# A change to a kernel

A Trainium2 kernel in Tile. Each change is traced through the code before it is run; then its result is given, and at the end why.

## The inputs

From the reference program:

~~~python
D_MODEL = 1024
BATCH = 1
SEQ = 256
DEPTH = 2
HEAD_DIM = 64
D_MIX = D_MODEL
D_CONV = D_MIX // 4
D_SSM = D_MIX // 4
D_SB = D_MIX // 4
D_NSA = D_MIX - D_CONV - D_SSM - D_SB
CONV_WIDTH = 3
SSM_GROUP = 16
SSM_N_GROUPS = D_SSM // SSM_GROUP
SSM_STATE = 64
SSM_DT_MIN = 1e-3
SSM_DT_MAX = 1e-1
SSM_MAX_RE = -1e-4
SB_HEADS = D_SB // HEAD_DIM
NSA_HEADS = D_NSA // HEAD_DIM
NSA_KV_HEADS = 2
NSA_HPG = NSA_HEADS // NSA_KV_HEADS
CMP_LEN = 32
CMP_STRIDE = 16
CMP_HIDDEN = 4 * HEAD_DIM
SLC_BLOCK = 64
SLC_TOPK = 16
WINDOW = 512
FORCE_BONUS = 1e4
NEG_INF = -1e30
Q_BLOCK = 128
ROPE_THETA = 10000.0
RMS_EPS = 1e-6
D_FF = 7 * D_MODEL // 2
N_EXPERTS = 8
TOP_K = 2
N_DENSE = (DEPTH + 1) // 2
N_MOE = DEPTH // 2
N_CONV_COLS = 3 * D_CONV
N_SSM_COLS = D_SSM
N_SB_COLS = 3 * D_SB
N_NSA_KV_COLS = 6 * NSA_KV_HEADS * HEAD_DIM
N_NSA_COLS = D_NSA + N_NSA_KV_COLS + 3 * NSA_HEADS
N_IN = N_CONV_COLS + N_SSM_COLS + N_SB_COLS + N_NSA_COLS
~~~

The reference program's inputs, by name, type and shape:

~~~text
x: float32 [1, 256, 1024]
c: float32 [1, 1024]
positions: int32 [1, 256]
ada_w: float32 [2, 1024, 6144]
ada_b: float32 [2, 6144]
norm_mix_g: float32 [2, 1024]
norm_ffn_g: float32 [2, 1024]
w_in: float32 [2, 1024, 2828]
w_out: float32 [2, 1024, 1024]
conv_w: float32 [2, 3, 256]
ssm_lam_re: float32 [2, 16, 64]
ssm_lam_im: float32 [2, 16, 64]
ssm_b_re: float32 [2, 16, 64, 16]
ssm_b_im: float32 [2, 16, 64, 16]
ssm_c_re: float32 [2, 16, 16, 64]
ssm_c_im: float32 [2, 16, 16, 64]
ssm_d: float32 [2, 256]
ssm_log_dt: float32 [2, 16]
ssm_w_glu: float32 [2, 256, 256]
nsa_q_norm_g: float32 [2, 64]
nsa_k_norm_g: float32 [2, 64]
cmp_pos_k: float32 [2, 32, 64]
cmp_pos_v: float32 [2, 32, 64]
cmp_k_w1: float32 [2, 2048, 256]
cmp_k_w2: float32 [2, 256, 64]
cmp_v_w1: float32 [2, 2048, 256]
cmp_v_w2: float32 [2, 256, 64]
ffn_w_gate: float32 [1, 1024, 3584]
ffn_w_up: float32 [1, 1024, 3584]
ffn_w_down: float32 [1, 3584, 1024]
moe_router: float32 [1, 1024, 8]
moe_w_gate: float32 [1, 8, 1024, 3584]
moe_w_up: float32 [1, 8, 1024, 3584]
moe_w_down: float32 [1, 8, 3584, 1024]
~~~

## The kernel

This version passes the check below. Parts that the changes do not touch are left out, as marked.

~~~python
import math
from contextlib import ExitStack
import numpy as np
import concourse.bass as bass
import concourse.tile as tile
from concourse import mybir
from concourse._compat import with_exitstack
F32 = mybir.dt.float32
F32R = mybir.dt.float32r
I32 = mybir.dt.int32
AF = mybir.ActivationFunctionType
OP = mybir.AluOpType
AX = mybir.AxisListType
PSUM = bass.MemoryType.PSUM
T, D, E = 256, 1024, 8
KD = D // 128
NT = T // 128
CAP = 96
PI = math.pi
MAGIC = 12582912.0
C1 = 6.28125
C2 = 2.0 * math.pi - 6.28125
INV_FREQ = [
# ... lines 24 to 31 left out
def _fields(spec):
    off, out = 0, {}
    for n, w in spec:
        out[n] = (off, w)
        off += w
    return out, off
SP, NSP = _fields([("gmix", 8), ("gffn", 8), ("bcol", 48), ("conv", 6), ("d8", 8), ("posk", 16), ("posv", 16),
                   ("qg", 64), ("kg", 64), ("gatew", 96), ("bre", 128), ("bim", 128), ("cre", 128), ("cim", 128),
                   ("kw2", 128), ("vw2", 128), ("wglu", 512), ("router", 256)])
CS, NCS = _fields([("ident", 128), ("tri", 128), ("negtri", 128), ("caus", 128), ("cmpadd", 32), ("cmpmul", 32),
                   ("iota", 128), ("invf", 32), ("tie", 64), ("j", 64), ("sel4", 4), ("hm", 4), ("sel8", 8)])
def consts():
    c = np.zeros((128, NCS), np.float32)
    p = np.arange(128)[:, None]
    f = np.arange(128)[None, :]
    def put(n, v):
        o, w = CS[n]
        c[:, o:o + w] = v
    put("ident", p == f)
    put("tri", p < f)
    put("negtri", -(p >= f).astype(np.float32))
    put("caus", np.where(f <= p, 0.0, -1e30))
    t = np.concatenate([p, p + 128], 1)[:, :, None]
    n = np.arange(16)[None, None, :]
    ok = (16 * n + 31 <= t) & (n < 15)
    put("cmpadd", np.where(ok, 0.0, -1e30).reshape(128, 32))
    put("cmpmul", ok.reshape(128, 32))
    put("iota", np.broadcast_to(f, (128, 128)))
    put("invf", np.asarray(INV_FREQ, np.float32)[None, :])
    e = np.arange(8)
    put("tie", (e[None, :] < e[:, None]).astype(np.float32).reshape(1, 64))
    put("j", np.arange(64)[None, :])
    put("sel8", p % 32 == np.arange(8)[None, :])
    put("hm", p // 16 == np.arange(4)[None, :])
    put("sel4", p == 32 * np.arange(4)[None, :])
    return c
def lay_out(I):
    g = {k: np.ascontiguousarray(v) for k, v in I.items()}
    o = {}
    o["x"] = np.ascontiguousarray(g["x"].reshape(T, KD, 128).transpose(2, 1, 0))
    o["cc"] = np.ascontiguousarray(g["c"].reshape(KD, 128).T)
    pos = g["positions"].reshape(T)
    n = np.minimum(16 * np.arange(16) + 31, T - 1)
    o["pos"] = np.ascontiguousarray(np.stack([pos[:128], pos[128:], pos[np.tile(n, 8)]], 1))
# ... lines 76 to 78 left out
    gt = np.concatenate([2816 + h * 3 + np.arange(3) for h in hp])
    perm = np.concatenate([np.arange(768, 1024), kv[0], kv[1], nq, kv[2], kv[4], np.arange(1536, 1792), kv[3], kv[5],
                           np.arange(1024, 1536), np.arange(256, 768), np.arange(0, 256)])
    o["w_in"] = blocks(g["w_in"][:, :, perm])
    o["s5p"] = np.ascontiguousarray(np.stack([
        np.stack([state_cols(g["ssm_lam_re"][l]), state_cols(g["ssm_lam_im"][l]),
                  state_cols(np.broadcast_to(g["ssm_log_dt"][l][:, None], (16, 64)))], 1)
        for l in range(2)], 1))
    sp = []
    for l in range(2):
        f = {}
        f["gmix"] = g["norm_mix_g"][l].reshape(KD, 128).T
        f["gffn"] = g["norm_ffn_g"][l].reshape(KD, 128).T
        f["bcol"] = g["ada_b"][l].reshape(48, 128).T
        f["conv"] = g["conv_w"][l].reshape(3, 2, 128).transpose(2, 1, 0).reshape(128, 6)
        f["d8"] = np.tile(g["ssm_d"][l].reshape(8, 32).T, (4, 1))
        f["posk"] = g["cmp_pos_k"][l].reshape(16, 128).T
        f["posv"] = g["cmp_pos_v"][l].reshape(16, 128).T
        f["qg"] = np.broadcast_to(g["nsa_q_norm_g"][l], (128, 64))
        f["kg"] = np.broadcast_to(g["nsa_k_norm_g"][l], (128, 64))
        f["gatew"] = g["w_in"][l][:, gt].reshape(KD, 128, 12).transpose(1, 0, 2).reshape(128, 96)
        for a, b in (("bre", "ssm_b_re"), ("bim", "ssm_b_im")):
            f[a] = g[b][l].reshape(8, 128, 16).transpose(1, 0, 2).reshape(128, 128)
        for a, b in (("cre", "ssm_c_re"), ("cim", "ssm_c_im")):
            f[a] = g[b][l].transpose(0, 2, 1).reshape(8, 128, 16).transpose(1, 0, 2).reshape(128, 128)
        f["kw2"] = g["cmp_k_w2"][l].reshape(2, 128, 64).transpose(1, 0, 2).reshape(128, 128)
        f["vw2"] = g["cmp_v_w2"][l].reshape(2, 128, 64).transpose(1, 0, 2).reshape(128, 128)
        f["wglu"] = g["ssm_w_glu"][l].reshape(2, 128, 256).transpose(1, 0, 2).reshape(128, 512)
        rw = np.zeros((128, KD, 32), np.float32)
        rw[:, :, :E] = g["moe_router"][0].reshape(KD, 128, E).transpose(1, 0, 2)
        f["router"] = rw.reshape(128, 256)
        sp.append(np.concatenate([np.asarray(f[n], np.float32) for n in SP], 1))
    o["sp"] = np.ascontiguousarray(np.stack(sp))
    ada = g["ada_w"].reshape(2, 4, 2, 128, 6, D).transpose(0, 4, 1, 3, 2, 5)
    o["ada_w"] = ada.reshape(2, 6, 4, 128, 2 * D)
    for hf in range(2):
        h = ada[0, :2, ..., hf * 512:hf * 512 + 512]
        o["ada_w"][0, hf] = h.transpose(1, 2, 3, 0, 4).reshape(4, 128, 2 * D)
    for n in ("w_out", "ffn_w_down", "moe_w_down"):
        o[n] = rows(g[n].reshape(-1, D), 2, D)
    for n in ("cmp_k_w1", "cmp_v_w1"):
        o[n] = rows(g[n].reshape(-1, 256), 8, 256)
    for n in ("moe_w_gate", "moe_w_up"):
        o[n] = np.ascontiguousarray(g[n][0].reshape(E, 2, 4, 128, 7, 512).transpose(0, 4, 1, 3, 2, 5))
    o["ffn_w_gate"], o["ffn_w_up"] = blocks(g["ffn_w_gate"]), blocks(g["ffn_w_up"])
    o["cst"] = consts()
    return o
def blocks(w):
    n = w.shape[0]
    return np.ascontiguousarray(w.reshape(n, KD, 128, -1, 256).transpose(0, 3, 2, 1, 4))
def rows(w, k, n):
    return np.ascontiguousarray(w.reshape(-1, k, 128, n).transpose(0, 2, 1, 3))
def state_cols(a):
    return np.ascontiguousarray(a).reshape(8, 128).T
RAW, WH, WL, NS2 = 9, 4, 3, 11
NB, NA, PREP, AT = 4, 2, 2, 12
@with_exitstack
def trunk(ctx: ExitStack, tc: tile.TileContext, I, out):
    nc = tc.nc
    V, S, G, PE = nc.vector, nc.scalar, nc.gpsimd, nc.tensor
    sb = ctx.enter_context(tc.tile_pool(name="sb", bufs=1))
    ps = ctx.enter_context(tc.tile_pool(name="ps", bufs=1, space=PSUM))
    cnt = [0]
    NPS = {"ps": 2, "acc": 6}
    def nm(n):
        cnt[0] += 1
        return f"{n}_{cnt[0]}"
    def st(shape, tag, bufs=1, dt=F32):
        return sb.tile(shape, dt, tag=tag, bufs=bufs, name=nm(tag))
    def s2(shape, dt=F32):
        return st(shape, "s2", NS2, dt)
    def bank(tag="acc"):
        return ps.tile([128, 512], F32, tag=tag, bufs=NPS[tag], name=nm(tag))
    def ts(o, a, s1, s2=None, op0=OP.mult, op1=None, eng=None):
        if s2 is None:
            (eng or V).tensor_scalar(o, a, s1, None, op0=op0)
        else:
            (eng or V).tensor_scalar(o, a, s1, s2, op0=op0, op1=op1)
    def tt(o, a, b, op=OP.mult):
        return V.tensor_tensor(o, a, b, op=op)
    def stt(o, a, s, b, op0=OP.mult, op1=OP.add):
        return V.scalar_tensor_tensor(o, a, s, b, op0=op0, op1=op1)
    def act(o, a, f, **k):
        S.activation(o, a, f, **k)
    cc = st([128, KD], "cc")
    nc.sync.dma_start(cc, I["cc"])
# ... lines 165 to 174 left out
    def C(n):
        o, w = CS[n]
        return cst[:, o:o + w]
    ident = C("ident")
    sps = {}
    NSA = SP["bcol"][0] + SP["bcol"][1]
    def load_sp(l):
        sps[l] = st([128, 2048], "sp")[:, :NSP - NSA]
        nc.sync.dma_start(sps[l], I["sp"][l, :, NSA:])
    def P(l, n, lo=0, hi=None):
        o, w = SP[n]
        s_, o = (spa[:, l], o) if o < NSA else (sps[l], o - NSA)
        return s_[:, o + lo:o + (w if hi is None else hi)]
    ones = st([128, 1], "ones")
    V.memset(ones, 1.0)
# ... lines 190 to 195 left out
    mix = st([128, 2048], "mix")
    KEPT, _ = _fields([("KT", 1024), ("s5_bb", 256), ("kcn", 128), ("sc", 128), ("rc", 96), ("rs", 96), ("hk", 64), ("s5_LP", 160), ("s5_cf", 32)])
    def kept(n, *shape):
        o, w = KEPT[n]
        names = " ".join("abcd"[:len(shape)])
        return mix[:, o:o + w].rearrange(f"p ({names}) -> p {names}", **dict(zip("abcd", shape)))
    spare = []
    def raw():
        if not spare:
            return st([128, 2048], "raw", RAW)
        spare.append(spare.pop(0))
        return st([128, 2048], spare[-1], RAW if spare[-1] == "raw" else 1)
    def load(src, a, b):
        r = raw()
        v = r[:, :a * b].rearrange("p (a b) -> p a b", a=a)
        nc.sync.dma_start(v, src)
        return v
    def split(v):
        shp = list(v.shape)
        n = shp[1] * shp[2]
        hi = st([128, 1024], "wh", WH, F32R)
        lo = st([128, 1024], "wl", WL, F32R)
        h = hi[:, :n].rearrange("p (a b) -> p a b", a=shp[1])
        w = lo[:, :n].rearrange("p (a b) -> p a b", a=shp[1])
        act(h, v, AF.Copy)
        tt(w, v, h.bitcast(F32), OP.subtract)
        return h, w
    def stream(src):
        a, b = src.shape[1], src.shape[2]
        v = load(src, a, b)
        step = max(1, 1024 // b)
        for k0 in range(0, a, step):
            h, w = split(v[:, k0:k0 + step])
            for k in range(step):
                yield k0 + k, h[:, k], w[:, k]
    def mm3(o, lh, ll, rh, rl, start, stop):
        PE.matmul(o, lh, rh, start=start, stop=False, skip_group_check=True)
        PE.matmul(o, lh, rl, start=False, stop=False, skip_group_check=True)
        return PE.matmul(o, ll, rh, start=False, stop=stop, skip_group_check=True)
    cond = st([128, KD], "cond")
    act(cond, cc, AF.Silu)
    mod = {}
    def run(*gens):
        for g in gens:
            for _ in g:
                pass
    def drive(main, sides):
        for _ in main:
            for g in list(sides):
                if next(g, 0) == 0:
                    sides.remove(g)
        while sides:
            for g in list(sides):
                if next(g, 0) == 0:
                    sides.remove(g)
    def ada_col(l, j, tag):
        accs = s2([128, 512]), s2([128, 512])
        for h in range(4):
            v = ada_load(l, j, h)
            for k in range(2):
                c = h * 2 + k
                for q in range(2):
                    w = v[:, k, q * 512:(q + 1) * 512]
                    if c:
                        stt(accs[q], w, cond[:, c:c + 1], accs[q])
                    else:
                        ts(accs[q], w, cond[:, :1])
            yield
        p = bank()
        for q in range(4):
            PE.matmul(p[32 * q:32 * q + 32, :256], ones.to_broadcast([128, 32]), accs[q // 2][:, (q % 2) * 256:(q % 2 + 1) * 256],
                      start=True, stop=True, skip_group_check=True)
        turn_row(l, j, tag, p)
        yield
    early = {}
    def ada_load(l, j, h):
        return load(I["ada_w"][l, j, h].rearrange("p (k f) -> p k f", k=2), 2, D)
    def turn_row(l, j, tag, p):
        r = s2([128, 2, 128])
        act(r.rearrange("p a b -> p (a b)"), p[:, :256], AF.Copy)
        for h in range(2):
            PE.matmul(p[:, 256 + h * 4:260 + h * 4], r[:, h], C("sel4"), start=True, stop=True, skip_group_check=True)
        m = mod[l, j] = st([128, KD], tag, 2 if tag == "c_gf" else 1)
        tt(m.rearrange("p (q h) -> p h q", h=2), p[:, 256:264].rearrange("p (h q) -> p h q", h=2),
           P(l, "bcol", j * 8, j * 8 + 8).rearrange("p (q h) -> p h q", h=2), OP.add)
    def ada_pe(l, j, tag):
        p = bank("ps" if (l, j) in early else "acc")
        for h in range(4):
            v = early[l, j][h] if (l, j) in early else ada_load(l, j, h)
            for k in range(2):
                for q in range(4):
                    PE.matmul(p[32 * q:32 * q + 32, :256], cond[:, h * 2 + k:h * 2 + k + 1].to_broadcast([128, 32]), v[:, k, q * 256:(q + 1) * 256],
                              start=(h == 0 and k == 0), stop=(h == 3 and k == 1), skip_group_check=True)
            yield
        turn_row(l, j, tag, p)
        yield
    def ada_half(l, hf):
        if not hf:
            mod[l, 0], mod[l, 1] = st([128, KD], "c_sh"), st([128, KD], "c_sc")
        p = bank()
        for h in range(4):
            v = load(I["ada_w"][l, hf, h].rearrange("p (k f) -> p k f", k=2), 2, D).rearrange("p k (j f) -> p k j f", j=2)
            for k in range(2):
                for q in range(4):
                    PE.matmul(p[32 * q:32 * q + 32, :256], cond[:, h * 2 + k:h * 2 + k + 1].to_broadcast([128, 32]),
                              v[:, k, q // 2, (q % 2) * 256:(q % 2 + 1) * 256],
                              start=(h == 0 and k == 0), stop=(h == 3 and k == 1), skip_group_check=True)
        r = s2([128, 2, 128])
        act(r.rearrange("p a b -> p (a b)"), p[:, :256], AF.Copy)
        for h in range(2):
            PE.matmul(p[:, 256 + h * 4:260 + h * 4], r[:, h], C("sel4"), start=True, stop=True, skip_group_check=True)
        for j in range(2):
            c = hf * 4
# ... lines 309 to 311 left out
    def row_of(col):
        r = []
        for h in range(2):
            dg = s2([128, 512])
            tt(dg.rearrange("p (c n) -> p c n", c=4), ident[:, None, :].to_broadcast([128, 4, 128]),
               col[:, h * 4:h * 4 + 4, None].to_broadcast([128, 4, 128]))
            p = bank()
            PE.matmul(p, ones.to_broadcast([128, 128]), dg, start=True, stop=True)
            q = s2([128, 512])
            act(q, p, AF.Copy)
            r.append(q)
        return r
    def reduce2pi(r, a, n):
        ts(n, a, 1.0 / (2 * PI), MAGIC, OP.mult, OP.add)
        ts(n, n, MAGIC, None, OP.subtract)
        stt(r, n, -C1, a)
        stt(r, n, -C2, r)
        ts(r, r, PI, -PI, OP.min, OP.max)
    def sincos(s, c, r, n):
        stt(n, r, -1.0, r, OP.mult, OP.max)
        act(s, r, AF.Sin)
        act(c, n, AF.Sin, scale=-1.0, bias=hpi[:, :1])
    s5w = {}
    def s5_prep(l):
# ... lines 336 to 340 left out
        RT = s2([128, 8, 64])
# ... lines 342 to 347 left out
        cr, ci = cf[:, l, 0, :, None].to_broadcast(v16), cf[:, l, 1, :, None].to_broadcast(v16)
        for q, (a, b) in enumerate(((br, cr), (bi, ci), (bi, cr), (br, ci))):
            tt(tmp[q][:, 0], a, b)
        tt(bb[:, 0], tmp[0][:, 0], tmp[1][:, 0], OP.subtract)
# ... lines 352 to 385 left out
        BT = st([128, 2, 8, 128], "xt", 2)
# ... lines 387 to 398 left out
        KT = kept("KT", 8, 128)
# ... lines 400 to 411 left out
    def rstd(src_ss, n, width, scale):
        ms = st([128, n], "ms", 2)
        pn = src_ss.shape[0]
        m = ms[:pn, :width]
        ts(m, src_ss, scale, 1e-6, OP.mult, OP.add)
        G.tensor_tensor(m, m, mhalf[:pn, :width], op=OP.pow)
        return ms
    def scales(between=None):
        p = bank()
        for k2 in range(KD // 2):
# ... lines 422 to 430 left out
        pt = tokens(p, "sel8", 1)
# ... lines 432 to 438 left out
    def tokens(p, sel, n):
        w = st([128, T], "k1", 3)
        act(w, p[:, :T], AF.Copy)
        pt = bank()
        for t in range(NT):
            newest[:] = [PE.matmul(pt[:, t * n:t * n + n], w[:, t * 128:(t + 1) * 128], C(sel)[:, :n], start=True, stop=True)]
        return pt
    def gain(l, which, scale, lo=0, hi=KD):
        gs = st([128, KD], "gs", 2)
        ts(gs[:, lo:hi], scale[:, lo:hi], 1.0, None, OP.add)
        tt(gs[:, lo:hi], gs[:, lo:hi], P(l, which, lo, hi))
        return gs
    def gained(gs, lo=0, hi=KD):
        u = {}
        for k2 in range(lo // 2, hi // 2):
            u[k2] = s2([128, 2, T])
            for kk in range(2):
                k = 2 * k2 + kk
                ts(u[k2][:, kk], x[:, k], gs[:, k:k + 1])
        return u
    def norm(l, which, shift, scale, old=None, lo=0, hi=KD):
        gs = gain(l, which, scale, lo, hi)
        rB, ah, al = old or (scales()[0], st([128, KD, T], "ah", 1, F32R), st([128, KD, T], "al", 1, F32R))
        u = gained(gs, lo, hi)
        for k2 in range(lo // 2, hi // 2):
            tt(u[k2], u[k2], rB[:, None, :].to_broadcast([128, 2, T]))
            for kk in range(2):
                k = 2 * k2 + kk
                act(ah[:, k], u[k2][:, kk], AF.Identity, bias=shift[:, k:k + 1])
                last = stt(al[:, k], u[k2][:, kk], shift[:, k:k + 1], ah[:, k].bitcast(F32), OP.add, OP.subtract)
        return rB, ah, al, last.ins
    def hop(n, l):
        for _ in range(1 + PAUSE.get((n, l), 0)):
            yield
    PAUSE = {('stick0', 0): 1, ('s52', 1): 3, ('compress4', 1): 6, ('rope_norm0', 1): 2, ('s51', 1): 4, ('stick3', 1): 4, ('compress3', 1): 3, ('sparse5', 0): 2, ('compress0', 0): 1, ('s58', 0): 4, ('compress4', 0): 3, ('conv_v0', 0): 1, ('extra0', 0): 2, ('s51', 0): 1, ('rope_norm1', 0): 4, ('rope0', 0): 4, ('gates0', 0): 7, ('s57', 0): 1, ('sparse1', 0): 1}
    ORDER = (6, 7, 4, 5, 8, 9, 10)
    def mixer(l, ah, al, extra=(), second=None, ahead=None):
# ... lines 476 to 478 left out
        def put_y(k, full):
            act(yh[:, k], full, AF.Copy)
            tt(yl[:, k], full, yh[:, k].bitcast(F32), OP.subtract)
        def prod(c, token, lo=0, hi=KD, tag="ps"):
            if not lo:
                bk[c] = bank(tag)
# ... lines 485 to 495 left out
        bk = {}
        R = {}
# ... lines 498 to 516 left out
        def s5():
            cT, sT, RT, Cs, BT, KT = s5w[l]
            U = s2([128, 8, 64])
# ... lines 520 to 529 left out
            W = [bank(), bank()]
# ... lines 531 to 534 left out
            W = [w.rearrange("p (i j) -> p i j", i=8) for w in W]
# ... lines 536 to 547 left out
            H = [s2([128, 8, 64]) for _ in range(2)]
# ... lines 549 to 606 left out
        def compress():
# ... lines 608 to 657 left out
            yield
        def rope_norm(dst, src, tabs, g, tmp):
            pn, n = src.shape[0], src.shape[1]
            xg, m1, m2 = tmp
# ... lines 662 to 691 left out
        def evac(c, name, scale, eng):
            R[name] = s2([128, 2, T])
            if eng == "act":
                act(fl(R[name]), bk[c], AF.Copy, scale=scale)
            else:
                V.tensor_copy(fl(R[name]), bk[c])
            yield
        def diag(a):
            d = a.rearrange("p (b n) -> p b n", b=3)[:, ::2]
            G.affine_select(d, d, pattern=[[0, 2], [1, 128]], base=0, channel_multiplier=-1, compare_op=OP.is_gt, fill=0.0)
# ... lines 702 to 736 left out
        def sticks():
            po = bank()
            gens = [stick(h, po) for h in range(4)]
            live = []
            while gens or live:
                if gens and len(live) < 2:
                    live.append(gens.pop(0))
                for g in list(live):
                    if next(g, 0) == 0:
                        live.remove(g)
                yield
# ... lines 748 to 796 left out
        def head(o, pov, pcT):
# ... lines 798 to 827 left out
            for j in range(2):
# ... lines 829 to 836 left out
                else:
                    V.tensor_copy(pTs, pT[:, :384])
                probs.append(pTs)
                yield
            PE.matmul(od, vc[:, o], pcT, start=True, stop=False, skip_group_check=True)
            for j in range(2):
                v = slice(j * 128 + g * 64, j * 128 + g * 64 + 64)
                pTs = probs[2 + j]
                PE.matmul(od, nv[:, 0, v], pTs[:, :256], start=False, stop=False, skip_group_check=True)
                PE.matmul(od[:, 128:], nv[:, 1, v], pTs[:, 256:384], start=False, stop=(j == 1), skip_group_check=True)
            yield
        def conv_v():
            R["cv"] = []
            for c in range(2):
                cv = st([128, T + 2], "cv", 2)
                V.memset(cv[:, 0:2], 0.0)
                tt(cv[:, 2:], bk[9][:, c * T:(c + 1) * T], R["gc"][:, c])
                R["cv"].append(cv)
            yield from hop("conv_v0", l)
            yv = R["yv"] = s2([128, 2, T])
            for c in range(2):
                w = lambda i: P(l, "conv", c * 3 + i, c * 3 + i + 1)
                cv = R["cv"][c]
                ts(yv[:, c], cv[:, 2:], w(2))
# ... lines 861 to 863 left out
        def conv_y():
            yv = R["yv"]
            tt(fl(yv), bk[10], fl(yv))
            for c in range(2):
                put_y(c, yv[:, c])
            yield
        sides = []
        def main():
            lo = [0] * 4
            if second:
                steps = second()
                for c in range(NB):
                    if c == NA:
                        next(steps)
                    run(prod(c, c > 1, 0, 4, "ps" if c < 2 else "acc"))
                    lo[c] = 4
                run(steps)
            yield from prod(0, False, lo[0])
            sides.append(gates())
            sides.append(s5())
            yield from prod(1, False, lo[1])
            sides.append(compress())
            yield from prod(2, True, lo[2])
            sides.append(rope(2, "qT", "qg"))
            yield from prod(3, True, lo[3])
            sides.append(rope(3, "kT", "kg"))
            did = set()
            for c in ORDER:
                yield from prod(c, c in (4, 5))
                did.add(c)
                if c in EV:
                    run(evac(c, *EV[c]))
                if c in (4, 6, 7) and did >= {4, 6, 7}:
                    sides.append(sticks())
                if c == 5:
                    sides.append(sparse())
                if c in (8, 9) and did >= {8, 9}:
                    sides.append(conv_v())
                if c == 10:
                    sides.append(conv_y())
        EV = {6: ("sq", 0.125, "act"), 7: ("sk", 1.0, "dve"), 4: ("sv", 1.0, "act"), 5: ("nv", 1.0, "act"),
              8: ("gc", 1.0, "act")}
        for g in extra:
            sides.append(g)
        drive(main(), sides)
        ahead()
        acc = [bank() for _ in range(4)]
        order = (2, 0, 1, 3)
        for n, k2 in enumerate(order):
            for kk, h, w in stream(I["w_out"][4 * l + k2]):
                k = k2 * 2 + kk
                product_T(acc, h, w, yh[:, k], yl[:, k], n == 0 and kk == 0, n == 3 and kk == 1)
        return acc
    def product_T(acc, h, w, rh, rl, start, stop):
        for c in range(KD):
            d = slice(c * 128, c * 128 + 128)
            mm3(acc[c // 2][:, (c % 2) * T:(c % 2 + 1) * T], h[:, d], w[:, d], rh, rl, start and c % 2 == 0, stop)
    def residual(acc, gate):
        for c in range(KD):
            i = stt(x[:, c], acc[c // 2][:, (c % 2) * T:(c % 2 + 1) * T], gate[:, c:c + 1], x[:, c])
    def ffn(l, ah, al, extra, ahead):
        acc = [bank() for _ in range(4)]
        wg, wu = I["ffn_w_gate"][0], I["ffn_w_up"][0]
        pend = []
        def down():
            k0, hh, hl = pend.pop(0)
            for c, h, w in stream(I["ffn_w_down"][k0 // 2]):
                k = k0 + c
                product_T(acc, h, w, hh[:, c * T:(c + 1) * T], hl[:, c * T:(c + 1) * T], k == 0, k == 27)
        def main():
            for f2 in range(14):
                if f2 == AT:
                    ahead()
                bk = []
                for src in (wg, wu):
                    p = bank("ps")
                    for k, h, w in stream(src[f2]):
                        for c in range(2):
                            cs = slice(c * 128, c * 128 + 128)
                            mm3(p[:, c * T:(c + 1) * T], h[:, cs], w[:, cs], ah[:, k], al[:, k], k == 0 and c == 0,
                                k == KD - 1)
                    bk.append(p)
                    yield
                sg = s2([128, 2 * T])
                act(sg, bk[0], AF.Silu)
                tt(sg, bk[1], sg)
                hh = s2([128, 2 * T], F32R)
                hl = s2([128, 2 * T], F32R)
                act(hh, sg, AF.Copy)
                tt(hl, sg, hh.bitcast(F32), OP.subtract)
                if pend:
                    down()
                    yield
                pend.append((f2 * 2, hh, hl))
            down()
            yield
        drive(main(), [extra])
        return acc
    def router(l, shift, scale):
# ... lines 963 to 969 left out
        dg = st([32, E], "dg8")
        ts(dg, ident[:32, :E], p[:32, :1])
        PE.matmul(p[:, 8:16], ones[:32].to_broadcast([32, 128]), dg, start=True, stop=True)
        shR = st([128, E], "shR")
        V.tensor_copy(shR, p[:, 8:16])
        routing.append((gs, gsR, shR))
        yield
    routing = []
    def moe(l, shift, fill):
        gs, gsR, shR = routing[0]
        pl = bank()
        for k in range(KD):
            q = 32 * (k % 4)
            PE.matmul(pl[q:q + 32, :T], gsR[:, k], x[:, k], start=k < 4, stop=k > 3, skip_group_check=True)
        part = [pl]
        rB, r = scales(lambda: part.append(tokens(pl, "sel8", 8)))
        pl = part[1]
        lg = st([128, NT, E], "lg")
# ... lines 988 to 991 left out
        y = st([128, NT, D], "yB")
        def turned(src, t, q):
            p = bank()
            for c in range(4):
                PE.transpose(p[:, c * 128:(c + 1) * 128], src[:, q * 4 + c, t * 128:(t + 1) * 128], ident)
            return p
        ee = [128, NT, E, E]
# ... lines 999 to 1017 left out
        pp = bank()
        PE.matmul(pp[:, :16], C("tri"), sel.rearrange("p t e -> p (t e)"), start=True, stop=False, skip_group_check=True)
        PE.matmul(pp[:, 8:16], ones.to_broadcast([128, 128]), sel[:, 0], start=False, stop=True, skip_group_check=True)
        sl = st([128, NT, E], "sl")
        stt(sl, pp[:, :16].rearrange("p (t e) -> p t e", t=NT), 1.0, sel, OP.add, OP.mult)
        ts(sl, sl, -1.0, None, OP.add)
        aT = st([128, KD, T], "xt", 2)
        for k2 in range(KD // 2):
            u = s2([128, 2, T])
            tt(u, x[:, 2 * k2:2 * k2 + 2], rB[:, None, :].to_broadcast([128, 2, T]))
            for kk in range(2):
                k = 2 * k2 + kk
                if kk:
                    act(aT[:, k], u[:, kk], AF.Identity, scale=gs[:, k:k + 1], bias=shift[:, k:k + 1])
                else:
                    ts(aT[:, k], u[:, kk], gs[:, k:k + 1], shift[:, k:k + 1], OP.mult, OP.add)
        for q in range(2):
            d = slice(q * 512, q * 512 + 512)
            for t in range(NT):
                p = turned(aT, t, q)
                act(ahi[:, t, d], p, AF.Copy)
                tt(alo[:, t, d], p, ahi[:, t, d].bitcast(F32), OP.subtract)
        def slots(e, off):
            So = st([128, NT, CAP], "cv", 2, F32R)
            for t in range(NT):
                ts(So[:, t], C("iota")[:, :CAP], off[:, t, e:e + 1], None, OP.is_equal)
            return So
        def gather(e, off):
            So = slots(e, off)
            XT = st([128, KD, CAP], "xt", 2)
            for k4 in range(2):
                p = bank("ps")
                for kk in range(4):
                    c = slice((k4 * 4 + kk) * 128, (k4 * 4 + kk + 1) * 128)
                    for n, src in enumerate((ahi, alo)):
                        for t in range(NT):
                            PE.matmul(p[:, kk * CAP:(kk + 1) * CAP], src[:, t, c], So[:, t],
                                      start=(n == 0 and t == 0), stop=(n == 1 and t == NT - 1))
                act(XT[:, k4 * 4:k4 * 4 + 4].rearrange("p a b -> p (a b)"), p[:, :4 * CAP], AF.Copy)
            ST = st([128, T], "k1", 3)
            p = bank("ps")
            for t in range(NT):
                PE.transpose(p[:CAP, t * 128:(t + 1) * 128], So[:, t].bitcast(F32), ident)
            act(ST[:CAP], p[:CAP, :T], AF.Copy)
            return XT, ST
        def scatter(e, ye, ST, part=(0, 1)):
            for q in part:
                d = slice(q * 512, q * 512 + 512)
                for t in range(NT):
                    p = bank("ps")
                    PE.matmul(p, ST[:CAP, t * 128:(t + 1) * 128], ye[q][:CAP], start=True, stop=True)
                    stt(y[:, t, d], p, ge[:, t, e:e + 1], y[:, t, d])
        def send():
            for q in range(2):
                d = slice(q * 512, q * 512 + 512)
                for t in range(NT):
                    nc.sync.dma_start(out[t * 128:(t + 1) * 128, d], y[:, t, d])
        wg, wu, wd = I["moe_w_gate"], I["moe_w_up"], I["moe_w_down"]
        ROUNDS = (((0, 0), (1, 0), (2, 0), (0, 2)), ((0, 1), (1, 1), (2, 1), (0, 3)), ((1, 2), (2, 2), (1, 3), (2, 3)))
        def hidden(e, u, XT, between=None):
            fbs = (2 * u, 2 * u + 1) if u < 3 else (6,)
            n = 512 if u < 3 else 256
            bk = [bank() for _ in range(3)]
            for k4 in range(2):
                ld = [load(src[e, fb, k4], 4, 512) for fb in fbs for src in (wg, wu)]
                if u < 3:
                    blocks_ = ld
                else:
                    blocks_ = [v[:, :, h * 256:h * 256 + 256] for h in range(2) for v in ld]
                for kk in range(4):
                    k = k4 * 4 + kk
                    for r, jobs in enumerate(ROUNDS):
                        for j, (g, b_) in enumerate(jobs):
                            PE.matmul(bk[r][32 * j:32 * j + 32, :n], XT[:, k, 32 * g:32 * g + 32], blocks_[b_][:, kk],
                                      start=(k == 0), stop=(k == KD - 1), skip_group_check=True)
                if between and not k4:
                    between()
            h0, h1 = s2([128, 512]), s2([128, 512])
            act(h0[:, :n], bk[0][:, :n], AF.Silu)
            tt(h0[:, :n], bk[1][:, :n], h0[:, :n])
            act(h1[64:, :n], bk[2][:64, :n], AF.Silu)
            tt(h1[64:, :n], bk[2][64:, :n], h1[64:, :n])
            return h0, h1, n
        def turn(h0, h1, n):
            t0, t1 = s2([128, 4, 128]), s2([128, 4, 64])
            m = n // 128
            p = bank("ps")
            for c in range(m):
                PE.transpose(p[:, c * 128:(c + 1) * 128], h0[:, c * 128:(c + 1) * 128], ident)
            act(t0[:, :m].rearrange("p a b -> p (a b)"), p[:, :n], AF.Copy)
            p = bank("ps")
            for c in range(m):
                PE.transpose(p[:, c * 64:(c + 1) * 64], h1[64:, c * 128:(c + 1) * 128], ident[64:, 64:])
            act(t1[:, :m].rearrange("p a b -> p (a b)"), p[:, :m * 64], AF.Copy)
            return t0, t1
        def down(e, u, t0, t1, acc):
            for half in range(2):
                m = 4 if u < 3 else 2
                row = 14 * e + 4 * u + half * m // 2
                for c in range(m):
                    if c % 2 == 0:
                        v = load(wd[row + c // 2], 2, D)
                    lhs = [t0[:, c, 32 * g:32 * g + 32] for g in range(3)]
                    if half:
                        lhs = [t0[:, c, 96:], t1[:, c, :32], t1[:, c, 32:]]
                    first, last = u == 0 and half == 0 and c == 0, u == 3 and half == 1 and c == m - 1
                    for r in range(3):
                        o = acc[r // 2][:, (r % 2) * 256:(r % 2) * 256 + 256]
                        for j in range(4):
                            g, q = (j, r) if j < 3 else (r, 3)
                            PE.matmul(o[32 * j:32 * j + 32], lhs[g], v[:, c % 2, q * 256:q * 256 + 256],
                                      start=first and r != 1, stop=last, skip_group_check=True)
        def gated(acc):
            ye = [s2([128, 512]) for _ in range(2)]
            tt(ye[0][:96], acc[0][:96], gB[0][:96])
            tt(ye[1][:96, :256], acc[1][:96, :256], gB[1][:96, :256])
            for r in range(3):
                tt(ye[1][32 * r:32 * r + 32, 256:], acc[r // 2][96:, (r % 2) * 256:(r % 2) * 256 + 256], gB[1][96:, 256:])
            return ye
        spare[:] = ["raw"] * RAW + ["yA", "sp", "mix"]
        nxt = gather(0, sl)
        fill()
        gB = []
        late = {}
        def unhurried():
            gB.extend(row_of(mod[l, 5]))
            pc = bank("ps")
            for t in range(NT):
                PE.matmul(pc[:, :E], ones.to_broadcast([128, 128]), sel[:, t], start=(t == 0), stop=(t == NT - 1))
            most = st([128, 1], "most")
            V.tensor_reduce(most, pc[:, :E], axis=AX.X, op=OP.max)
            mosti = st([128, 1], "mosti", dt=I32)
            V.tensor_copy(mosti, most)
            late["fullest"] = nc.values_load(mosti[:1, :1], min_val=0, max_val=T)
            for q in range(2):
                for t in range(NT):
                    act(y[:, t, q * 512:(q + 1) * 512], turned(x, t, q), AF.Copy)
        prev = None
        done = None
        for e in range(E):
            XT, ST = nxt
            acc = [bank() for _ in range(2)]
            for u in range(4):
                got = []
                h = hidden(e, u, XT, (lambda: got.extend(turn(*prev[2]))) if prev else None)
                if done and u == 1:
                    scatter(*done)
                    done = None
                if prev:
                    down(*prev[:2], *got, prev[3])
                    if prev[1] == 3:
                        done = (prev[0], gated(prev[3]), prev[4])
                prev = (e, u, h, acc, ST)
                if e == 0 and u == 0:
                    unhurried()
                if u == 2 and e + 1 < E:
                    nxt = gather(e + 1, sl)
        got = turn(*prev[2])
        down(*prev[:2], *got, acc)
        scatter(E - 1, gated(acc), ST)
        send()
        def beyond(e, off):
            XT, ST = gather(e, off)
            acc = [bank() for _ in range(2)]
            for fb in range(7):
                pr = []
                for src in (wg, wu):
                    p = bank()
                    for k4 in range(2):
                        v = load(src[e, fb, k4], 4, 512)
                        for kk in range(4):
                            k = k4 * 4 + kk
                            PE.matmul(p[:CAP], XT[:, k], v[:, kk], start=(k == 0), stop=(k == KD - 1))
                    pr.append(p)
                sg = s2([128, 512])
                act(sg[:CAP], pr[0][:CAP], AF.Silu)
                tt(sg[:CAP], pr[1][:CAP], sg[:CAP])
                pt = bank("ps")
                for c in range(4):
                    PE.transpose(pt[:, c * CAP:(c + 1) * CAP], sg[:CAP, c * 128:(c + 1) * 128], ident[:CAP, :CAP])
                hT = s2([128, 512])
                act(hT[:, :4 * CAP], pt[:, :4 * CAP], AF.Copy)
                for c2 in range(2):
                    v = load(wd[14 * e + 2 * fb + c2], 2, D)
                    for c in range(2):
                        k = fb * 4 + c2 * 2 + c
                        for q in range(2):
                            PE.matmul(acc[q][:CAP], hT[:, (2 * c2 + c) * CAP:(2 * c2 + c + 1) * CAP],
                                      v[:, c, q * 512:(q + 1) * 512], start=(k == 0), stop=(k == 27))
            ye = [s2([128, 512]) for _ in range(2)]
            for q in range(2):
                tt(ye[q][:CAP], acc[q][:CAP], gB[q][:CAP])
            scatter(e, ye, ST)
        for n in range(1, -(-T // CAP)):
            with tc.If(late["fullest"] > n * CAP):
                off = st([128, NT, E], "sl2")
                ts(off, sl, -float(n * CAP), None, OP.add)
                for e in range(E):
                    beyond(e, off)
                send()
    def chain(*gens):
        for g in gens:
            yield from g
    def small_params(l):
        load_sp(l)
        yield
    old = scales()[0], st([128, KD, T], "ah", 1, F32R), st([128, KD, T], "al", 1, F32R)
    posf = st([128, 3], "posf")
    V.tensor_copy(posf, posi)
    rc = kept("rc", 3, 32)
    rs = kept("rs", 3, 32)
    ra, rn = s2([128, 3, 32]), s2([128, 3, 32])
    tt(ra, C("invf")[:, None, :].to_broadcast([128, 3, 32]), posf[:, :, None].to_broadcast([128, 3, 32]))
    reduce2pi(ra, ra, rn)
    sincos(rs, rc, ra, rn)
    w3 = [128, 2, 8]
    def small(n):
        return st(w3, "s5_" + n)
    lre, lim, ldt = s5p[:, :, 0], s5p[:, :, 1], s5p[:, :, 2]
    re_, e_, n_, r_, p_ = small("re"), small("e"), small("n"), small("r"), small("p")
    ni = st(w3, "s5_ni", dt=I32)
    def exp_exact(o, a):
        ts(r_, a, -120.0, 88.0, OP.max, OP.min)
        ts(n_, r_, 1.4426950408889634, MAGIC, OP.mult, OP.add)
        ts(n_, n_, MAGIC, None, OP.subtract)
        stt(r_, n_, -0.693359375, r_)
        stt(r_, n_, 2.12194440e-4, r_)
        ts(p_, r_, 1.0 / 5040, 1.0 / 720, OP.mult, OP.add)
        for c in (1.0 / 120, 1.0 / 24, 1.0 / 6, 0.5, 1.0, 1.0):
            tt(p_, p_, r_)
            ts(p_, p_, c, None, OP.add)
        ts(n_, n_, 127.0, 0.0, OP.add, OP.max)
        V.tensor_copy(ni, n_)
        ts(ni, ni, 23, None, OP.logical_shift_left)
        tt(o, p_, ni.bitcast(F32))
# ... lines 1253 to 1264 left out
    LP = kept("s5_LP", 2, 2, 5, 8)
# ... lines 1266 to 1276 left out
    LB = st([128, 2, 2, 4, 8], "s5_LB")
# ... lines 1278 to 1304 left out
    with tc.issue_after(i):
        for _ in range(PREP):
            next(prep)
    def second():
        ada_half(0, 1)
        yield
        i = norm(0, "gmix", mod[0, 0], mod[0, 1], old, 4, KD)[3]
        with tc.issue_after(i):
            run(prep)
    tags = ["c_sh", "c_sc", "c_g", "c_shf", "c_scf", "c_gf"]
    def ada(l, j):
        return (ada_col if (l, j) in DVE else ada_pe)(l, j, tags[j])
    DVE = [(1, 0), (1, 1), (1, 2), (1, 4)]
    phase = [[(0, 2), (0, 3), (0, 4)], [0] + DVE, []]
    between = [[(0, 5)], [(1, 3)], [(1, 5)]]
    def extras(i):
        def later():
            yield from router(1, mod[1, 3], mod[1, 4])
        def pause():
            yield from hop("extra0", i)
        gens = [pause()] + [ada(*u) if u else chain(small_params(1), s5_prep(1)) for u in phase[i]]
        return chain(*gens, later()) if i == 2 else chain(*gens)
    def ahead(i):
        for u in between[i]:
            early[u] = [ada_load(*u, h) for h in range(4)]
    def fill(i):
        with tc.issue_after(newest[0].ins) if i == 2 else ExitStack():
            for u in between[i]:
                run(ada(*u))
    acc = mixer(0, *old[1:], [extras(0)], second, lambda: ahead(0))
    residual(acc, mod[0, 2])
    a = norm(0, "gffn", mod[0, 3], mod[0, 4])
    fill(0)
    acc = ffn(0, *a[1:3], extras(1), lambda: ahead(1))
    residual(acc, mod[0, 5])
    a = norm(1, "gmix", mod[1, 0], mod[1, 1])
    fill(1)
    acc = mixer(1, *a[1:3], [extras(2)], None, lambda: ahead(2))
    residual(acc, mod[1, 2])
    moe(1, mod[1, 3], lambda: fill(2))
def kernel(**inputs):
    import concourse.bacc as _bacc
# ... lines 1347 to 1350 left out
    for name, a in laid.items():
        arrays[f"in_{name}_dram"] = a
        aps[name] = nc.dram_tensor(f"in_{name}_dram", a.shape, mybir.dt.from_np(a.dtype), kind="ExternalInput").ap()
    out = nc.dram_tensor("out_0_dram", (T, D), mybir.dt.float32, kind="ExternalOutput").ap()
# ... lines 1355 to 1359 left out
~~~

## The check

Each version is built for the chip and then run in the instruction-level simulator with its race detector on. The run must end, and the outputs must be finite and agree with the reference within bounds. A version can fail by a data race, a semaphore race, a deadlock, NaN or inf, wrong values, a read of memory that it has not written, or a refusal by the build. The simulator fills memory that was never written with NaN and refuses most reads of bytes that still belong to an earlier tile. Tile gives a tile its slot at its first write; tiles of one tag take their slots in the order in which the code first writes them, while other ready work may be reordered; a deadlock over slots is found when the kernel is built. The race detector takes semaphore waits and drains, with what follows from them, as order. Queue order serves between TensorE's matmuls and transposes, except in the row-tile case below; on another engine it does not order a compute instruction's write after an earlier compute instruction's read, whatever the distance. It also counts as data races, when nothing orders them, two engines on one PSUM bank and 32-partition quadrant, reads included; two matmuls from different row tiles of one tiling mode into one bank and quadrant; and two Pool instructions in which different Q7 cores both read or both write the same 16 partitions, the cores being counted from each operand's start partition. A wait on an engine's compute instruction covers its earlier compute instructions. Most reads of SBUF or PSUM bytes last written under another tensor's name are refused, padding included.

## Change 1, to the kernel above

~~~diff
--- before.py
+++ after.py
@@ -118,8 +118,11 @@
         o[n] = rows(g[n].reshape(-1, D), 2, D)
     for n in ("cmp_k_w1", "cmp_v_w1"):
         o[n] = rows(g[n].reshape(-1, 256), 8, 256)
-    for n in ("moe_w_gate", "moe_w_up"):
-        o[n] = np.ascontiguousarray(g[n][0].reshape(E, 2, 4, 128, 7, 512).transpose(0, 4, 1, 3, 2, 5))
+    gu = np.stack([g["moe_w_gate"][0], g["moe_w_up"][0]], 2).reshape(E, KD, 128, 2, 3584)
+    o["moe_w_in"] = np.ascontiguousarray(
+        gu[..., :3072].reshape(E, KD, 128, 2, 3, 2, 512).transpose(0, 4, 1, 2, 5, 3, 6)).reshape(E, 3, KD, 128, 4, 512)
+    o["moe_w_end"] = np.ascontiguousarray(
+        gu[..., 3072:].reshape(E, 4, 2, 128, 2, 2, 256).transpose(0, 1, 3, 2, 5, 4, 6)).reshape(E, 4, 128, 8, 256)
     o["ffn_w_gate"], o["ffn_w_up"] = blocks(g["ffn_w_gate"]), blocks(g["ffn_w_up"])
     o["cst"] = consts()
     return o
@@ -1072,26 +1075,24 @@
                 d = slice(q * 512, q * 512 + 512)
                 for t in range(NT):
                     nc.sync.dma_start(out[t * 128:(t + 1) * 128, d], y[:, t, d])
-        wg, wu, wd = I["moe_w_gate"], I["moe_w_up"], I["moe_w_down"]
+        wi, we, wd = I["moe_w_in"], I["moe_w_end"], I["moe_w_down"]
         ROUNDS = (((0, 0), (1, 0), (2, 0), (0, 2)), ((0, 1), (1, 1), (2, 1), (0, 3)), ((1, 2), (2, 2), (1, 3), (2, 3)))
-        def hidden(e, u, XT, between=None):
-            fbs = (2 * u, 2 * u + 1) if u < 3 else (6,)
+        def hidden(e, u, XT, step=None):
             n = 512 if u < 3 else 256
             bk = [bank() for _ in range(3)]
-            for k4 in range(2):
-                ld = [load(src[e, fb, k4], 4, 512) for fb in fbs for src in (wg, wu)]
+            for k in range(KD):
                 if u < 3:
-                    blocks_ = ld
-                else:
-                    blocks_ = [v[:, :, h * 256:h * 256 + 256] for h in range(2) for v in ld]
-                for kk in range(4):
-                    k = k4 * 4 + kk
-                    for r, jobs in enumerate(ROUNDS):
-                        for j, (g, b_) in enumerate(jobs):
-                            PE.matmul(bk[r][32 * j:32 * j + 32, :n], XT[:, k, 32 * g:32 * g + 32], blocks_[b_][:, kk],
-                                      start=(k == 0), stop=(k == KD - 1), skip_group_check=True)
-                if between and not k4:
-                    between()
+                    v = load(wi[e, u, k], 4, 512)
+                elif k % 2 == 0:
+                    w = load(we[e, k // 2], 8, 256)
+                if u == 3:
+                    v = w[:, k % 2 * 4:k % 2 * 4 + 4]
+                for r, jobs in enumerate(ROUNDS):
+                    for j, (g, b_) in enumerate(jobs):
+                        PE.matmul(bk[r][32 * j:32 * j + 32, :n], XT[:, k, 32 * g:32 * g + 32], v[:, b_],
+                                  start=(k == 0), stop=(k == KD - 1), skip_group_check=True)
+                if step:
+                    step(k)
             h0, h1 = s2([128, 512]), s2([128, 512])
             act(h0[:, :n], bk[0][:, :n], AF.Silu)
             tt(h0[:, :n], bk[1][:, :n], h0[:, :n])
@@ -1111,8 +1112,8 @@
             act(t1[:, :m].rearrange("p a b -> p (a b)"), p[:, :m * 64], AF.Copy)
             return t0, t1
         def down(e, u, t0, t1, acc):
+            m = 4 if u < 3 else 2
             for half in range(2):
-                m = 4 if u < 3 else 2
                 row = 14 * e + 4 * u + half * m // 2
                 for c in range(m):
                     if c % 2 == 0:
@@ -1127,6 +1128,7 @@
                             g, q = (j, r) if j < 3 else (r, 3)
                             PE.matmul(o[32 * j:32 * j + 32], lhs[g], v[:, c % 2, q * 256:q * 256 + 256],
                                       start=first and r != 1, stop=last, skip_group_check=True)
+                    yield
         def gated(acc):
             ye = [s2([128, 512]) for _ in range(2)]
             tt(ye[0][:96], acc[0][:96], gB[0][:96])
@@ -1152,62 +1154,39 @@
             for q in range(2):
                 for t in range(NT):
                     act(y[:, t, q * 512:(q + 1) * 512], turned(x, t, q), AF.Copy)
-        prev = None
-        done = None
+        steps = []
+        def finish(e, u, h, acc, ST):
+            yield
+            t = turn(*h)
+            yield
+            yield from down(e, u, *t, acc)
+            if u == 3:
+                ye = gated(acc)
+                yield
+                for q in range(2):
+                    scatter(e, ye, ST, [q])
+                    yield
+        def step(k):
+            for _ in range(1 + (k > 5)):
+                if steps and next(steps[0], 0) == 0:
+                    steps.pop(0)
         for e in range(E):
             XT, ST = nxt
             acc = [bank() for _ in range(2)]
             for u in range(4):
-                got = []
-                h = hidden(e, u, XT, (lambda: got.extend(turn(*prev[2]))) if prev else None)
-                if done and u == 1:
-                    scatter(*done)
-                    done = None
-                if prev:
-                    down(*prev[:2], *got, prev[3])
-                    if prev[1] == 3:
-                        done = (prev[0], gated(prev[3]), prev[4])
-                prev = (e, u, h, acc, ST)
+                h = hidden(e, u, XT, step)
+                steps.append(finish(e, u, h, acc, ST))
                 if e == 0 and u == 0:
                     unhurried()
                 if u == 2 and e + 1 < E:
                     nxt = gather(e + 1, sl)
-        got = turn(*prev[2])
-        down(*prev[:2], *got, acc)
-        scatter(E - 1, gated(acc), ST)
+        run(*steps)
         send()
         def beyond(e, off):
             XT, ST = gather(e, off)
             acc = [bank() for _ in range(2)]
-            for fb in range(7):
-                pr = []
-                for src in (wg, wu):
-                    p = bank()
-                    for k4 in range(2):
-                        v = load(src[e, fb, k4], 4, 512)
-                        for kk in range(4):
-                            k = k4 * 4 + kk
-                            PE.matmul(p[:CAP], XT[:, k], v[:, kk], start=(k == 0), stop=(k == KD - 1))
-                    pr.append(p)
-                sg = s2([128, 512])
-                act(sg[:CAP], pr[0][:CAP], AF.Silu)
-                tt(sg[:CAP], pr[1][:CAP], sg[:CAP])
-                pt = bank("ps")
-                for c in range(4):
-                    PE.transpose(pt[:, c * CAP:(c + 1) * CAP], sg[:CAP, c * 128:(c + 1) * 128], ident[:CAP, :CAP])
-                hT = s2([128, 512])
-                act(hT[:, :4 * CAP], pt[:, :4 * CAP], AF.Copy)
-                for c2 in range(2):
-                    v = load(wd[14 * e + 2 * fb + c2], 2, D)
-                    for c in range(2):
-                        k = fb * 4 + c2 * 2 + c
-                        for q in range(2):
-                            PE.matmul(acc[q][:CAP], hT[:, (2 * c2 + c) * CAP:(2 * c2 + c + 1) * CAP],
-                                      v[:, c, q * 512:(q + 1) * 512], start=(k == 0), stop=(k == 27))
-            ye = [s2([128, 512]) for _ in range(2)]
-            for q in range(2):
-                tt(ye[q][:CAP], acc[q][:CAP], gB[q][:CAP])
-            scatter(e, ye, ST)
+            for u in range(4):
+                run(finish(e, u, hidden(e, u, XT), acc, ST))
         for n in range(1, -(-T // CAP)):
             with tc.If(late["fullest"] > n * CAP):
                 off = st([128, NT, E], "sl2")
~~~

### Trace

1. The diff, hunk by hunk.
 - `lay_out`: `moe_w_gate` and `moe_w_up` give way to `moe_w_in` (E,3,KD,128,4,512) and `moe_w_end` (E,4,128,8,256).
 - `hidden`: one load per `k` (u < 3) or per two `k` (u = 3), in rotation over raw, yA, sp and mix; three acc banks; calls `step(k)`.
 - `down`: becomes a generator, one yield per `c`; `m` hoisted.
 - Expert loop: `finish` generators in a FIFO `steps`, advanced by `step`; it touches s2, ps, acc, k1, y.
 - `beyond`: reuses `hidden` and `finish`.

2. Does `moe_w_in` put the right columns where `ROUNDS` expects them? `gu` is (E,1024,2,3584) viewed as (e,k,p,src,col). The first 3072 columns split to (u,fb,512), since 3·2·512 = 3072. The transpose (0,4,1,2,5,3,6) yields (e,u,k,p,fb,src,512), so the block index is fb·2+src. The old `ld` list ran `for fb in fbs for src in (wg, wu)`, also fb·2+src. Row `k` is rows 128k to 128k+127, as `k4 * 4 + kk` was. Identical data.

3. The tail: columns 3072 to 3583 become (e,k2,kk,p,src,h,256), and the transpose gives (e,k2,p,kk,h,src,256). The index is kk·4+h·2+src. `w[:, k % 2 * 4:k % 2 * 4 + 4]` picks kk, leaving h·2+src. The old list was `for h in range(2) for v in ld`, also h·2+src. For k = 5, `w` was loaded at k = 4 from `we[e, 2]`, and slice 4:8 is its second half. Shapes: 4·512 and 8·256 are both 2048, the raw width; `v[:, b_]` is [128,512] or [128,256], matching `:n`.

4. Are the new names reachable as inputs? The printed loop `for name, a in laid.items()` makes a DRAM tensor per laid name. Lines 1347 to 1350 are left out. No printed use of the old names remains: `wg, wu` in moe were read only in `hidden` and `beyond`, both rewritten; the ones in `ffn` are its own locals.

5. Step counts. `finish` for u < 3 yields 1 + 1 + 8 = 10 times, so it needs 11 nexts to pop. For u = 3 it yields 1 + 1 + 4 + 1 + 2 = 9, needing 10 nexts. Each `hidden` supplies 6 + 2·2 = 10. `next(...)` returns None at a yield, and `None == 0` is false, so only exhaustion pops. Demand per expert is 43 against 40 supplied, so a backlog grows. Does it run out of slots?

6. Backlog by hand. hidden(0,0): steps empty. hidden(0,1): F00 does all its work but is not popped. hidden(0,2): one pop, nine of F01. hidden(0,3): two for F01, eight of F02. hidden(1,0): three for F02, seven of F03, reaching `gated`. At the start of hidden(e,0) the backlog is 13 for e = 1, 16 for e = 2, and 31 for e = 7.

7. s2 has 11 slots. gB holds two for good, each waiting `h` holds two, a running t0/t1 two, `ye` two.
 - Middle, end of hidden(1,0): ye 2, gB 2, h10 2, six in all.
 - Expert 7. End of hidden(7,0): 21 nexts left, F62 and F63 not started; with h70 that is 6 + 2 = 8.
 - hidden(7,2) starts at 33: F62 pops, F63 turns with h63, h70, h71 live: 6 + 2 + 2 = 10.
 - hidden(7,3) starts at 34, uses 1 on F63 and 9 on F70, leaving 2 + 11 + 11 = 24. At h73's first write t70, h71, h72, h73 and gB are live: 2 + 6 + 2 = 10.
 - After the loop, turning F71: h71, h72, h73, t and gB, again 10.
 The backlog after a `hidden` never holds more than two unturned `finish` objects, since three would need about 30 nexts. `ye` is first written after the last read of t in `down`, so the two do not add. Ten fit in eleven, provided no left-out line of moe keeps two more s2 tiles through the loop; of the printed ones, `u`, and `r` of `turn_row`, end before it, and `dg` of `row_of` ends in `unhurried`.

8. acc has 6 banks. A live `hidden` holds three. Can acc of expert e-1 and of expert e be live together, making seven? `steps` is FIFO: F(e,0)'s first matmul in `down` comes after F(e-1,3)'s `gated` in code. So the old pair's last reader precedes the new pair's first write, and the peak is 5. `unhurried` uses bank() after hidden(0,0)'s three are read and before acc(0) is written.

9. ps has 2 banks. `turn`, `scatter` of one `q`, and `gather` each finish their bank use within one call, with no yield while a ps tile waits for a reader. No cycle arises.

10. k1 (3) and xt (2). `gather(e + 1)` follows hidden(e,2), with ST(e) live and perhaps ST(e-1). At e = 6: hidden(6,0) starts at 28, so F53 still has nexts due as hidden(6,2) ends at worst; ST(5), ST(6), ST(7) make three. ST(4) was scattered during expert 5. XT is read only in `hidden`, so XT(e) and XT(e+1) fill two slots.

11. Raw tiles. `down` keeps `v` over one yield, while `hidden` loads one or two more. The rotation of nine raw plus yA, sp and mix sees far fewer live than the old four-at-once loads. hidden(0,0) still makes eight loads before `unhurried`.

12. PSUM flags under interleaving. `first` sets start on r = 0 and r = 2 only; r = 1 shares acc[0] and finds its bits cleared. The Trainium skill's PSUM page says `first_mm` clears the whole bank on the quadrants written; the hidden matmuls that now fall between go to other banks, so nothing disturbs the partial sums. All contractions start at row 0 over 128 rows, so two row tiles never share a bank.

13. Reads before writes. `scatter` reads y and `gated` reads gB; both are written by `unhurried` after hidden(0,0), before the first `step` that reaches F03. `finish` takes h, acc and ST as arguments, so a later loop pass does not rebind them. `run(*steps)` drains everything before `send()`.

14. `beyond`: `hidden(e, u, XT)` with no step, then the whole `finish`. Banks 3 and 2, at most five live; s2 h, t, ye, gB at most 6. `gated` covers 96 = CAP rows and reads gB at partitions 96 up, which `row_of` writes on all 128. The output is accumulated in y by `scatter` as before.

15. Weighing. No fault was found in layout, slots, banks or flags. The riskiest access is h73's s2 pair with the backlog at its peak, closed by `NS2` of 11 against ten live. A remaining risk lies in left-out lines holding s2 tiles. The forecast is that the version passes.

Verdict before the run: it passes the check (chance of passing: 88 in 100).

### Result

The version passed the check. It also gave the right result on a Trainium2 chip.

## Why change 1 passed

A near version deadlocked:

~~~text
DeadlockException: Deadlock detected!
Tile s2_1518_12332 (needed by I-12340, InstActivation from kernel.py::165) is waiting for a slot of tag 's2' of pool 'sb' (bufs=11); all of that tag's slots are held by s2_1008_7108, s2_1011_7114, s2_1446_11550, s2_1447_11551, s2_1466_11763, s2_1467_11764, s2_1483_11988, s2_1484_11989, s2_1505_12238, s2_1506_12239, s2_1517_12331.
Tile yA_1562_12746 (needed by I-12747, InstDMACopy from kernel.py::214) is waiting for a slot of tag 'yA' of pool 'sb' (bufs=1); all of that tag's slots are held by yA_1541_12519.
[cut]
~~~

From that version to this one:

~~~diff
--- before.py
+++ after.py
@@ -1168,8 +1168,7 @@
                     yield
         def step(k):
-            if steps and next(steps[0], 0) == 0:
-                steps.pop(0)
-                if steps:
-                    next(steps[0])
+            for _ in range(1 + (k > 5)):
+                if steps and next(steps[0], 0) == 0:
+                    steps.pop(0)
         for e in range(E):
             XT, ST = nxt
~~~

The pass could most easily have broken at the eleven `s2` slots (`NS2`). Each `finish` holds its `h0`, `h1` until `turn` reads them, and `steps` is a queue, so a lagging queue piles up pairs.

The line that keeps pace is `for _ in range(1 + (k > 5))`: a `hidden` gives 6 + 4 = 10 advances. `finish` takes 11 advances for u < 3 and 10 for u = 3, so 43 per expert against 40. The backlog grows by 3 per expert, reaching 34 before `hidden(7,3)`, and ten slots suffice.

The near version made one call per `k`, eight per `hidden`, with one extra advance only when a generator ended. An expert then costs about 39 calls against 32 given, so the lag grows by about 7.

Its message shows all eleven slots held: likely `gB` (`s2_1008`, `s2_1011`), four further pairs, and `s2_1517`, whose partner `s2_1518` an `InstActivation` needs. The message does not say which tiles are `h` and which come from `turn`. The load waiting on `yA` is likely a consequence.

The deciding rule fits code and message: a held slot is freed only after its tile's last use, so that use must be able to run ahead of the write that waits for the slot.

The trace in hindsight. Steps 5 to 7 decided it; 43 against 40, the backlogs 13, 31, 33, 34 and ten live slots recount correctly.

Step 10 is false: "F53 still has nexts due as hidden(6,2) ends". F53 has 8 left when `hidden(6,2)` starts and takes 8 of its 10, so ST(5) is done and only ST(6) and ST(7) are live.

Step 11 is false in a detail: "`hidden` loads one or two more". Between two successive advances `hidden` makes at most one load, and none inside the double advance of `k > 5`; the conclusion on raw tiles stands.

Step 12 is false: "All contractions start at row 0 over 128 rows". `h1[64:, ...]` starts at row 64, and `ST[:CAP]` covers 96 rows; each such `ps` tile takes a single row position, so no clash follows.

Step 7's proviso and step 4 rested on left-out lines; the pass settles both for this build.

To carry over. When work is deferred into a queue of generators, compare advances needed with advances given per round, and multiply the lag over all rounds into live tiles against the tag's slots.
